# A change to a kernel

A Trainium2 kernel in Tile. Each change is traced through the code before it is run; then its result is given, and at the end why.

## The inputs

From the reference program:

~~~python
D_MODEL = 1024
BATCH = 1
SEQ = 2048
DEPTH = 1
DEC_BATCH = 8
DEC_SEQ = 4
PAST_LEN = 2048
PAGE_SIZE = 128
HEAD_DIM = 64
CONV_W = D_MODEL // 4
ATTN_W = D_MODEL // 2
MEM_W = D_MODEL // 4
ATTN_HEADS = ATTN_W // HEAD_DIM
MEM_HEADS = MEM_W // HEAD_DIM
CONV_GROUPS = CONV_W // HEAD_DIM
D_MIX = CONV_W + ATTN_W + MEM_W
CONV_WIDTH = 3
N_MEM = 256
DILATED_CONFIGS = ((128, 1), (512, 4), (2048, 16))
WINDOW_MAX = 2048
ATTN_BLOCK = 128
ALIBI_MAX = 8.0
RMS_EPS = 1e-6
SPLITS = (CONV_W, CONV_W, CONV_W, ATTN_W, ATTN_W, ATTN_W, MEM_W, D_MIX)
D_IN = sum(SPLITS)
kernel_name = "hymba_conv_dilated_alibi_memxattn_step"
F32 = jnp.float32
_drawn_inputs = setup_inputs
def setup_inputs(seed: int = 0) -> dict:
    key = jax.random.key(seed)
    ks = jax.random.split(key, 20)
    n_buf = min(WINDOW_MAX, PAST_LEN)
    nrm = jax.random.normal
    return {
        "x_prompt": nrm(ks[0], (BATCH, SEQ, D_MODEL), F32),
        "x_sample": nrm(ks[1], (DEC_BATCH, DEC_SEQ, D_MODEL), F32),
        "mem_prompt": nrm(ks[2], (BATCH, N_MEM, D_MODEL), F32),
        "cache_win_k": nrm(ks[3], (DEPTH, DEC_BATCH, n_buf, ATTN_HEADS, HEAD_DIM), F32),
        "cache_win_v": nrm(ks[4], (DEPTH, DEC_BATCH, n_buf, ATTN_HEADS, HEAD_DIM), F32),
        "cache_conv": nrm(ks[5], (DEPTH, DEC_BATCH, CONV_WIDTH - 1, CONV_W), F32),
        "cache_mem_k": nrm(ks[6], (DEPTH, DEC_BATCH, N_MEM, MEM_HEADS, HEAD_DIM), F32),
        "cache_mem_v": nrm(ks[7], (DEPTH, DEC_BATCH, N_MEM, MEM_HEADS, HEAD_DIM), F32),
        "g_in": 1.0 + 0.02 * nrm(ks[8], (DEPTH, D_MODEL), F32),
        "w_in": nrm(ks[9], (DEPTH, D_MODEL, D_IN), F32) * D_MODEL ** -0.5,
        "conv_w": nrm(ks[10], (DEPTH, CONV_WIDTH, CONV_W), F32) * CONV_WIDTH ** -0.5,
        "g_mem": 1.0 + 0.02 * nrm(ks[11], (DEPTH, D_MODEL), F32),
        "w_mem_kv": nrm(ks[12], (DEPTH, D_MODEL, 2 * MEM_W), F32) * D_MODEL ** -0.5,
        "w_out": nrm(ks[13], (DEPTH, D_MIX, D_MODEL), F32) * D_MIX ** -0.5,
        "g_final": 1.0 + 0.02 * nrm(ks[14], (D_MODEL,), F32),
    }
def setup_inputs(seed=0):
    import zlib
    import numpy as np
    out = dict(_drawn_inputs(seed))
    spreads = {}
    factors = {'g_mem': 8.025, 'g_final': 8.259}
    for name, (base, spread) in spreads.items():
        noise = np.random.default_rng([zlib.crc32(name.encode()), seed]).standard_normal(out[name].shape)
        drawn = base * np.exp(spread * noise) if base else spread * noise
        out[name] = __import__('jax').numpy.asarray(drawn.astype(out[name].dtype))
    for name, factor in factors.items():
        out[name] = (out[name] * factor).astype(out[name].dtype)
    return out
~~~

## The kernel

This version passes the check below. Parts that the changes do not touch are left out, as marked.

~~~python
from contextlib import ExitStack, contextmanager, nullcontext
import concourse.bass as bass
import concourse.tile as tile
from concourse import mybir
from concourse.masks import make_identity
from concourse._compat import with_exitstack
F = mybir.dt.float32
R = mybir.dt.float32r
BF = mybir.dt.bfloat16
I32 = mybir.dt.int32
AF = mybir.ActivationFunctionType
OP = mybir.AluOpType
AX = mybir.AxisListType
PSUM = bass.MemoryType.PSUM
DRAM = bass.MemoryType.DRAM
D = 1024
T = 2048
NS = 32
NR = T + NS
H = 8
HM = 4
# ... lines 22 to 27 stand in the diff
def ap_of(x, off, dims):
    return bass.AP(tensor=x.tensor, offset=x.offset + off, ap=dims)
def sample_attention(tc, stack, env):
    nc = tc.nc
    psP, psT, dqs, dmix = (env[k] for k in ("psA", "psQ", "dqs", "dmix"))
    ident, ones, pi, pf = (env[k] for k in ("ident", "ones", "pi", "pf"))
    ck, cv, cmk, cmv, s_k, s_v = (env[k] for k in ("ck", "cv", "cmk", "cmv", "s_k", "s_v"))
    sp = stack.enter_context(tc.tile_pool(name="smp", bufs=1, side="right", reuse_waits="tile"))
    def bits(name, shift, mask):
        t = sp.tile([128, 1], I32, name=name + "_i")
        o = sp.tile([128, 1], F, name=name)
        nc.vector.tensor_scalar(t, pi, shift, mask, op0=OP.arith_shift_right, op1=OP.bitwise_and)
        nc.vector.tensor_copy(o, t)
        return o
    def line(name, n, pattern):
        t = sp.tile([128, n], F, name=name)
        nc.gpsimd.iota(t, pattern=pattern, base=0, channel_multiplier=0, allow_small_or_imprecise_dtypes=True)
        return t
    j4 = line("j4", 4, [[1, 4]])
    dts = sp.tile([128, 4, 4], F, name="dts")
    tm = sp.tile([128, 4], F, name="tm")
    dj = sp.tile([128, 4], F, name="dj")
    nc.vector.tensor_scalar(dj, j4, pf, None, op0=OP.subtract)
    nc.vector.tensor_scalar(tm, dj, 0.0, BIG, op0=OP.is_gt, op1=OP.mult)
    nc.vector.scalar_tensor_tensor(dts[:, 0], dj, 128.0, tm, op0=OP.add, op1=OP.add)
    nc.vector.memset(tm, 0.0)
    nc.vector.tensor_scalar(tm, tm, pf, -4.0, op0=OP.add, op1=OP.mult)
    nc.vector.tensor_scalar(dts[:, 1], tm, 512.0, None, op0=OP.add)
    nc.vector.tensor_scalar(dts[:, 2], tm, 4.0, 2048.0, op0=OP.mult, op1=OP.add)
    ip = bits("ip", 0, 3)
    bp = bits("bp", 2, 31)
    nc.vector.tensor_scalar(dj, j4, ip, None, op0=OP.subtract)
    nc.vector.tensor_scalar(tm, dj, 0.0, BIG, op0=OP.is_lt, op1=OP.mult)
    nc.vector.tensor_add(dts[:, 3], dj, tm)
    mult = sp.tile([128, 4], F, name="mult")
    nc.vector.tensor_scalar(tm, dj, 0.0, None, op0=OP.is_ge)
    nc.vector.tensor_scalar(mult, dj, 0.0, 2.0, op0=OP.is_equal, op1=OP.mult)
    nc.vector.tensor_add(mult, mult, tm)
    bt = sp.tile([128, 4, 4, 8], F, name="bt")
    for h in range(H):
        nc.vector.tensor_scalar(bt[:, :, :, h], dts, -SLOPE[h], None, op0=OP.mult)
    other = line("other", 8, [[1, 8]])
    nc.vector.tensor_scalar(other, other, bp, -BIG, op0=OP.not_equal, op1=OP.mult)
# ... lines 71 to 73 left out
    nc.vector.tensor_scalar(hcol, hcol, hp, None, op0=OP.is_equal)
    sel = line("sel", 16, [[1, 16]])
    nc.vector.tensor_scalar(sel, sel, bjp, None, op0=OP.is_equal)
# ... lines 77 to 84 left out
    turn = [0]
    @contextmanager
    def pool():
        with tc.tile_pool(name="smpx", bufs=1, side="right", reuse_waits="tile") as p:
# ... lines 89 to 100 left out
    def attend(sc, nset, items_of, width, row0, mul):
        Rm = sp.tile([128, 8, 32], F, name="sR")
# ... lines 103 to 105 left out
        pt = psT.tile([128, 4, 128], F, name="qk")
        for hf in range(2):
# ... lines 108 to 110 left out
        pb = psT.tile([128, 4, 128], F, name="qk")
        for hf in range(2):
# ... lines 113 to 124 left out
        pl = psT.tile([128, 4, 128], F, name="qk")
        for hf in range(2):
# ... lines 127 to 130 left out
        for hf in range(2):
            po = psP.tile([128, 1024], F, name="acc")
# ... lines 133 to 145 left out
            pc = psT.tile([128, 4, 128], F, name="qk")
            nch = width // 128
            for cc in range(nch):
                nc.tensor.matmul(pc[:, cc, 0:16], om[:, cc * 128:(cc + 1) * 128], sel, start=(cc == 0), stop=True,
                                 skip_group_check=True)
# ... lines 151 to 235 left out
def tile_step(ctx, tc, x_prompt, x_sample, mem_prompt, ck, cv, cconv, cmk, cmv, g_in, w_in, conv_w,
# ... lines 237 to 239 left out
    cp = ctx.enter_context(tc.tile_pool(name="consts", bufs=1))
    dr = ctx.enter_context(tc.tile_pool(name="scratch", bufs=1, space=DRAM))
    psR = ctx.enter_context(tc.tile_pool(name="psR", bufs=1, space=PSUM))
    class Ring:
        def __init__(self, ids):
            self.ids, self.n = ids, 0
        def tile(self, shape, dtype, name=None):
            self.n += 1
            t = psR.tile([128, 512], dtype, name="b%d" % self.ids[self.n % len(self.ids)])
            if len(shape) == 3:
                return t.rearrange("p (a b) -> p a b", a=shape[1])
            if len(shape) == 4:
                return t.rearrange("p (a b c) -> p a b c", a=shape[1], b=shape[2])
            return t
    psP, psQ, psT = Ring((0, 1)), Ring((2, 3)), Ring((4, 5))
    psA = ctx.enter_context(tc.tile_pool(name="psA", bufs=1, space=PSUM))
# ... lines 256 to 262 left out
    dmix = dr.tile([1024, NR], F, name="dmix")
    dqs = dr.tile([NS, 768], F, name="dqs")
    ident = cp.tile([128, 128], F, name="ident")
# ... lines 266 to 275 left out
    memv = cp.tile([128, 2, HM * 64], F, name="memv")
# ... lines 277 to 291 left out
    def load_w(src, c0, lo_eng):
        hi = wp.tile([128, 8, 128], R, name="whi")
        lo = wp.tile([128, 8, 128], R, name="wlo")
        for a in range(0, 8, 4):
            raw = wp.tile([128, 4, 128], F, name="wraw")
# ... lines 297 to 306 left out
    NA = T // 2 + NS
    GROUPS = [("A", 0, 384), ("A", 384, 384), ("A", 768, 288), ("B", 0, 512), ("B", 512, 512)]
    hT = {}
# ... lines 310 to 324 left out
        for _ in proj_steps(*args):
# ... lines 326 to 352 left out
    hA = ctx.enter_context(tc.tile_pool(name="rowsA", bufs=1))
    hA2 = p0.enter_context(tc.tile_pool(name="rowsA2", bufs=1))
    wp = p0.enter_context(tc.tile_pool(name="weights", bufs=2))
    hT["A"] = [(hA2 if i else hA).tile([128, 2, 8, n], R, name="hA%d" % i) for i, n in enumerate((384, 384, NA - 768))]
    with ExitStack() as p1:
        hB = p1.enter_context(tc.tile_pool(name="rowsB", bufs=1, side="right"))
        hT["B"] = [hB.tile([128, 8, 1024], R, name="hB_" + s) for s in ("hi", "lo")]
        with ExitStack() as pv:
            wv = pv.enter_context(tc.tile_pool(name="wv", bufs=1, side="right"))
            wk = pv.enter_context(tc.tile_pool(name="work1", bufs=2, side="right"))
            def first_rms(xt):
                sq = wk.tile([128, D], BF, name="sq", bufs=1)
                parts = [wk.tile([128, 1], F, name="ss") for _ in range(2)]
                for k in range(2):
                    sl = slice(k * 512, (k + 1) * 512)
# ... lines 368 to 375 left out
            def norm_t(src, n, gt, hs, c0):
# ... lines 377 to 382 left out
                for k in range(2 if src is None else 1):
                    sl = slice(k * 512, (k + 1) * 512) if src is None else slice(0, D)
                    nc.vector.scalar_tensor_tensor(xt[:n, sl], xt[:n, sl], ss[:n], gt[:n, sl], op0=OP.mult, op1=OP.mult)
                hi, lo = hs
                for a in range(0, 8, 4):
                    pt = psT.tile([128, 4, 128], F, name="pt")
# ... lines 389 to 402 left out
            def values(rb, half, c0):
                if rb == 16:
                    c0 = NA - 128
                (hh, hl), p = rows_at(half, c0)
                ps = psP.tile([128, 512], F, name="pp")
                mm3(ps, lambda d: hh[:, d, p:p + 128], lambda d: hl[:, d, p:p + 128], lambda d: wvh[:, d], lambda d: wvl[:, d])
                vt = wk.tile([128, 512], F, name="vt", bufs=1)
                if rb < 16:
                    nc.vector.tensor_copy(vt, ps)
                    nc.sync.dma_start(pv_r[rb], vt)
                else:
                    nc.vector.tensor_copy(vt[96:], ps[96:])
                    nc.sync.dma_start(s_v[0].rearrange("b s h e -> (b s) (h e)"), vt[96:])
            r0 = rows(0)
            for i in range(4):
                raw = f32(wp.tile([128, 8, 128], R, name=("whi", "wlo")[i % 2])).rearrange("p (a b) c -> p a (b c)", a=2)
# ... lines 419 to 424 left out
            def memory():
# ... lines 426 to 430 left out
                for ct in range(4):
# ... lines 432 to 438 left out
                    if ct < 2:
                        mh, ml = mt[:, 256:512], mt[:, 512:768]
# ... lines 441 to 444 left out
                    pt = psT.tile([128, 4, 128], F, name="pt")
# ... lines 446 to 452 left out
                    dst = (p_mk if ct < 2 else p_mv)[0, 0].rearrange("(a p) h e -> p a (h e)", p=128)
# ... lines 454 to 468 left out
        zw = p0.enter_context(tc.tile_pool(name="zw", bufs=2, reuse_waits="tile"))
        kw = p1.enter_context(tc.tile_pool(name="kw", bufs=1, side="right", reuse_waits="tile"))
        def q_out(pr, qraw):
            for q in range(4):
                part = qraw[:, 512 * q:512 * q + 512]
                hi = zw.tile([128, 512], R, name="ehi")
                lo = zw.tile([128, 512], R, name="elo")
# ... lines 476 to 481 left out
            pt = psT.tile([128, 4, 128], F, name="pt")
# ... lines 483 to 507 left out
        def k_out(pr, kraw):
            for q in range(4):
                part = kraw[:, 512 * q:512 * q + 512]
                hi = zw.tile([128, 512], R, name="ehi")
                lo = zw.tile([128, 512], R, name="elo")
# ... lines 513 to 517 left out
                pt = psT.tile([128, 4, 128], F, name="pt")
# ... lines 519 to 524 left out
            pt = psT.tile([128, 4, 128], F, name="pt")
# ... lines 526 to 549 left out
        for c in range(2):
# ... lines 551 to 566 left out
            nc.vector.tensor_scalar(y[:, :T], u[:, :T], w[2], None, op0=OP.mult)
            def tap(k, yo, ui):
                nc.vector.scalar_tensor_tensor(yo, ui, w[k], yo, op0=OP.mult, op1=OP.add)
            tap(1, y[:, 128:T], u[:, :T - 128])
            tap(0, y[:, 256:T], u[:, :T - 256])
# ... lines 572 to 575 left out
            pt = psT.tile([128, 4, 128], F, name="pt")
            nc.tensor.transpose(pt[:, 0, :16], ccs[:, c * 128:(c + 1) * 128], ident[:16, :16])
            nc.vector.tensor_copy(us[:, :, 0:2], pt[:, 0, :16].rearrange("p (b k) -> p b k", k=2))
            nc.vector.tensor_copy(us[:, :, 2:6], u[:, T:].rearrange("p (b k) -> p b k", k=4))
            ys = y[:, T:].rearrange("p (b k) -> p b k", k=4)
            nc.vector.tensor_scalar(ys, us[:, :, 2:6], w[2], None, op0=OP.mult)
# ... lines 582 to 586 left out
            nc.vector.tensor_copy(uc[:, 17:18], u[:, T - 1:T])
            pt = psT.tile([128, 4, 128], F, name="pt")
            nc.tensor.transpose(pt[:18, 0], uc, ident)
            un = kw.tile([18, 128], F, name="un")
            nc.scalar.activation(un, pt[:18, 0], AF.Copy)
            nc.sync.dma_start(s_cv[0].rearrange("b k c -> (b k) c")[:, c * 128:(c + 1) * 128], un[:16])
            nc.sync.dma_start(p_cv[0, 0][:, c * 128:(c + 1) * 128], un[16:18])
            def ev_cb(ps, half, o, n):
                for a, cc, m in split_cols(half, o, n):
                    nc.vector.tensor_mul(y[:, cc:cc + m], y[:, cc:cc + m], ps[:, a:a + m])
                for a, cc, m in split_cols(half, o, n):
                    nc.sync.dma_start(dmix[c * 128:(c + 1) * 128, cc:cc + m], y[:, cc:cc + m])
# ... lines 599 to 604 left out
            return proj_steps(wcol, W0["z"] + ct * 128, lambda ps, half, o, n: ev_z(ps, half, o, n, ct), halves, nc.gpsimd,
                              wz if ct >= 6 else None)
        wz = {}
        for ct in range(8):
            for _ in z_proj(ct, "AB" if ct < 8 - ZL else "B"):
                pass
        env = dict(locals())
        with tc.high_priority(1700):
            sample_attention(tc, p1, env)
    def z_last():
        steps = [z_proj(ct, "A") for ct in range(8 - ZL, 8)]
        for g in range(3):
            for x in steps:
                next(x)
                yield
            if g == 0:
                units[1].load_qk()
    p2 = ctx.enter_context(ExitStack())
    wk = p2.enter_context(tc.tile_pool(name="work2", bufs=2, side="right", reuse_waits="tile"))
# ... lines 624 to 629 stand in the diff
        def tile(self, shape, dtype, name=None):
            if name in ("ks", "qh", "ql"):
                i = ("ks", "qh", "ql").index(name)
                return hT["A"][0].rearrange("p s c n -> p (s c n)")[:, T * i:T * i + T]
# ... lines 634 to 642 stand in the diff
        return qh, ql
    parts_ = [None, None]
    dmax = [dr.tile([64, 32], F, name="dmax%d" % i) for i in range(2)]
    psQ, psT = Ring((2, 3, 4)), Ring((5,))
    class Maxima:
        def __init__(self, turn, Rm, n):
            if parts_[turn] is None:
                parts_[turn] = keys[turn].tile([128, 64, 5], F, name="mparts")
                nc.gpsimd.memset(parts_[turn], -BIG)
            self.parts, self.Rm, self.n, self.d = parts_[turn], Rm, n, dmax[turn]
        def add(self, out, scores):
            nc.vector.tensor_reduce(out, scores, axis=AX.X, op=OP.max, apply_transpose=True)
        def finish(self, half):
            sl = slice(32 * half, 32 * half + 32)
            m = wk.tile([128, 32], F, name="mx")
            nc.vector.tensor_reduce(m, self.parts[:, sl, 0:self.n], axis=AX.X, op=OP.max)
            pt = psT.tile([128, 4, 128], F, name="pt")
            nc.tensor.transpose(pt[:32, 0], m, ident)
            mc = wk.tile([32, 32], F, name="mc")
            nc.vector.tensor_reduce(mc, pt[:32, 0].rearrange("p (q c) -> p c q", q=4), axis=AX.X, op=OP.max)
            nc.sync.dma_start(self.d[sl], mc)
            nc.sync.dma_start(self.Rm[:, 1024 * half:1024 * half + 1024], ap_of(self.d, 1024 * half, [[0, 128], [1, 1024]]))
    class Sums:
        def __init__(self):
            self.ps = psP.tile([128, 4, 128], F, name="pp")
            self.first = [True] * 4
        def add(self, g, c0, n, weights, last=False):
            out = self.ps.rearrange("p a b -> p (a b)")[32 * g:32 * g + 32, c0:c0 + n]
            if weights.ndim == 3:
                out = out.rearrange("p (x y) -> p x y", y=weights.shape[2])
            nc.tensor.matmul(out, ones32, weights, start=self.first[g], stop=last, skip_group_check=True)
            self.first[g] = False
# ... lines 675 to 677 left out
    def finish_head(o_sb, sums, row, at):
        rx = wk.tile([128, 16, 64], F, name="rx", bufs=1)
        ls = rx[:, 0:8].rearrange("p (a b) c -> p a (b c)", a=4)
        with tc.high_priority(700):
            nc.scalar.activation(ls.rearrange("p a (J b) -> p a J b", b=8),
                                 sums.ps.rearrange("p x y -> p (x y)").rearrange("p (J a b) -> p a J b", a=4, b=8), AF.Copy)
        yield at
        pt = psP.tile([128, 4, 128], F, name="pp")
        for a in range(4):
            nc.tensor.transpose(pt[:, a], ls[:, a], ident)
        rl = wk.tile([128, 16], F, name="rl")
        with tc.high_priority(700):
            nc.vector.reciprocal(rl.rearrange("p (a g) -> p a g", g=4), pt[:, :, 0::32])
            mark["spread"] = nc.scalar.activation(rx, rl.unsqueeze(2).to_broadcast([128, 16, 64]), AF.Copy)
        for k in range(2):
            yield at + 0.24 + 0.04 * k
            pb = psP.tile([128, 4, 128], F, name="pp")
            for i in range(4):
                c = 8 * k + 2 * i
                nc.tensor.transpose(pb[:, i], rx[:, c:c + 2].rearrange("p a e -> p (a e)"), ident)
            nc.vector.tensor_mul(o_sb[:, 4 * k:4 * k + 4], o_sb[:, 4 * k:4 * k + 4], pb)
        for g in range(2):
            dst = dmix[row:row + 64, :T].rearrange("p (r g b) -> p g r b", g=2, b=128)[:, g]
            nc.sync.dma_start(dst, o_sb[g * 64:(g + 1) * 64])
    def qk(out, keys, a, b):
        nc.tensor.matmul(out, keys, a, start=True, stop=False)
        nc.tensor.matmul(out, keys, b, start=False, stop=True)
    def biased(S, dt, sl, ps):
        nc.vector.scalar_tensor_tensor(S, dt, sl, ps, op0=OP.mult, op1=OP.add)
    class Head:
        def __init__(self, h, turn):
            self.h, self.turn, self.kr = h, turn, None
        def load_qk(self):
            h, kp = self.h, keys[self.turn]
            self.ks = kp.tile([128, T], R, name="ks")
            nc.sync.dma_start(f32(self.ks[0:64]), dk_hi[h * 64:(h + 1) * 64])
            nc.sync.dma_start(f32(self.ks[64:128]), dk_lo[h * 64:(h + 1) * 64])
            self.q = q_load(h * 64, self.turn)
        def load_v(self):
            vp = vals[self.turn]
            v1 = vp.tile([128, 16, 64], F, name="v1")
            v2 = vp.tile([128, 4, 4, 64], F, name="v2")
            v3 = vp.tile([128, 16, 64], F, name="v3")
            vsrc = p_v[0, 0, :, self.h, :]
            nc.sync.dma_start(v3, vsrc.rearrange("(b r) e -> b r e", r=16))
            for r4 in range(4):
                nc.sync.dma_start(v2[:, r4], vsrc.rearrange("(j k r) e -> r k j e", r=4, k=128)[r4])
            nc.sync.dma_start(v1, vsrc.rearrange("(j k) e -> k j e", k=128))
            self.v = v1, v2, v3
        def regroup(self, d, parts):
            if self.kr is None:
                self.kr = keys[self.turn].tile([128, T], R, name="kr")
# ... lines 730 to 732 left out
        def scores(self):
            sl = -SLOPE[self.h]
            kp, vp = keys[self.turn], vals[self.turn]
            ks, (qh, ql) = self.ks, self.q
            kr = self.kr
            qh4 = qh.rearrange("p (r u) -> p r u", r=4)
            ql4 = ql.rearrange("p (r u) -> p r u", r=4)
            Rm = vp.tile([128, T], F, name="Rm")
            S3 = vp.tile([128, 4, 16, 32], F, name="S3")
            SS = vp.tile([128, 16, 4, 2, 32], F, name="SS")
            self.Rm, self.S1, self.S2, self.S3 = Rm, SS, [], S3
            mx = self.mx = Maxima(self.turn, Rm, 5)
            parts = mx.parts.rearrange("p (r J) s -> p r J s", r=4)
            d3 = dt3.rearrange("p (J b) -> p J b", b=8)
            for rp in range(8):
                r4, a0 = rp // 2, 2 * (rp % 2)
                ps = psQ.tile([128, 2, 256], F, name="qk")
# ... lines 750 to 760 left out
            for jq in range(4):
                S = SS[:, 4 * jq:4 * jq + 4]
                for jp in range(2):
                    ps = psQ.tile([128, 2, 256], F, name="qk").rearrange("p j (r J c) -> p j r J c", r=4, J=2)
# ... lines 765 to 782 left out
            for r4 in range(4):
                S = vp.tile([128, 4, 8, 32], F, name="S", bufs=4)
                self.S2.append(S)
                for jp in range(2):
                    ps = psQ.tile([128, 2, 256], F, name="qk").rearrange("p j (J c) -> p j J c", c=32)
# ... lines 788 to 804 left out
        def values(self):
            S1, S2, S3 = self.S1, self.S2, self.S3
            mr = self.Rm.rearrange("p (r J c) -> p r J c", r=4, c=32)
            v1, v2, v3 = self.v
            po = psA.tile([128, 2, 512], F, name="acc")
            po4 = po.rearrange("p R (J a b) -> p R a J b", a=4, b=8)
            sums = Sums()
# ... lines 812 to 815 left out
            def weights2(r4):
                S = S2[r4]
# ... lines 818 to 829 left out
            self.mx.finish(1)
            weights3(1)
            for r4 in range(2, 4):
                weights2(r4)
            for jq in range(4):
                S = S1[:, 4 * jq:4 * jq + 4]
# ... lines 836 to 838 left out
                nc.gpsimd.tensor_sub(S[:, :, :, 0], S[:, :, :, 0], own)
                nc.gpsimd.tensor_sub(S[:, :n, :, 1], S[:, :n, :, 1], nxt)
                w = nc.scalar.activation(S[:, :n], S[:, :n], AF.Exp)
                if jq == 1:
                    mark["weights"] = w
                if n < 4:
                    nc.scalar.activation(S[:, 3, :, 0], S[:, 3, :, 0], AF.Exp)
            def products2(rh):
                for j in range(4):
                    n = 256 if j < 3 else 128
                    for g in range(2):
                        r4 = 2 * rh + g
                        pv(rh, g, po[:, rh, 128 * j:128 * j + n], v2[:, r4, j], S2[r4][:, j, 0:n // 32].rearrange("p J c -> p (J c)"))
            def products3(rh):
                for a in range(4):
                    for g in range(2):
                        r = 4 * a + 2 * rh + g
                        pv(rh, g, po4[:, rh, a], v3[:, r], S3[:, 2 * rh + g, :, 8 * a:8 * a + 8])
            yield 0.60
            products2(0)
            yield 0.65
            products3(0)
            yield 0.68
            products3(1)
            for g in range(4):
                sums.add(g, 0, 512, S3[:, g].rearrange("p J c -> p (J c)"))
            yield 0.77
            products2(1)
            yield 0.80
            for g in range(4):
                sums.add(g, 0, 512, S2[g][:, :, 0:4].rearrange("p j J c -> p j (J c)"))
            for g in range(4):
                sums.add(g, 128, 384, S2[g][:, 0:3, 4:8].rearrange("p j J c -> p j (J c)"))
            for jq in range(4):
                yield (0.84, 0.91, 0.97, 1.05)[jq]
                for j in range(4 * jq, 4 * jq + 4):
                    m = 2 if j < 15 else 1
                    for rh in range(2):
                        for g in range(2):
                            pv(rh, g, po[:, rh, 32 * j:32 * j + 32 * m], v1[:, j],
                               S1[:, j, 2 * rh + g, 0:m].rearrange("p J c -> p (J c)"), last=(j == 15))
            o_sb = wk.tile([128, 8, 128], F, name="osb", bufs=1)
            o_v = o_sb.rearrange("p (a r) (J b) -> p r a J b", r=2, b=8)
            for rh in range(2):
                nc.scalar.activation(o_v[:, rh], po4[:, rh], AF.Copy)
            yield 1.12
            for g in range(4):
                sums.add(g, 32, 480, S1[:, 0:15, g, 1])
# ... lines 887 to 947 stand in the diff
        while a or b:
            if a and (not b or done >= 0):
                with tc.high_priority(350):
                    a = next(first, "end") != "end"
                done -= n2
            elif b:
                b = next(second, "end") != "end"
                done += n1
    streams = []
    def advance(to):
        while True:
            due = [x for x in streams if x[0] <= to]
            if not due:
                return
            x = min(due, key=lambda y: y[0])
            place = next(x[1], None)
            if place is None:
                streams.remove(x)
            else:
                x[0] = place - x[2]
    def period(scores, n, values):
        streams.append([0.0, values, 0.0])
        for i in range(n):
            advance(i / n)
            with tc.high_priority(350):
                next(scores, None)
        with tc.high_priority(350):
            for _ in scores:
                pass
        advance(1.0)
# ... lines 978 to 991 stand in the diff
        units[n + 1].load_qk()
        for k in range(2):
            yield 0.37 + 0.09 * k
            with behind("spread"):
# ... lines 996 to 1001 stand in the diff
                units[n + 1].regroup(16, (2 * k, 2 * k + 1))
    def periods(first, last, n):
        for i in range(first, last):
            streams.append([0.0, loads(i), 0.0])
# ... lines 1006 to 1038 stand in the diff
    nc.sync.dma_start(gf, ap_of(g_final, 0, [[0, 128], [1, D]]))
    class Rows:
        def __init__(self, rb, banks):
            self.rb, self.banks = rb, banks
            self.n, self.c0 = (128, rb * 128) if rb < 16 else (NS, T)
            self.mx = ow.tile([128, 8, 128], F, name="mx", bufs=2)
            self.zt = ow.tile([128, 8, 128], F, name="zg", bufs=2)
            self.mh = ow.tile([128, 8, 128], R, name="mh")
            self.ml = ow.tile([128, 8, 128], R, name="ml")
            self.xt = ow.tile([128, D], F, name="xo", bufs=3)
            self.ps = [b() for b in banks]
            self.count = 0
        def load(self):
            n, c0 = self.n, self.c0
            nc.sync.dma_start(self.zt[:, :, :n], dz.rearrange("(c p) n -> p c n", p=128)[:, :, c0:c0 + n])
            nc.sync.dma_start(self.xt[:n], xr[self.rb] if self.rb < 16 else xs)
        def part(self, a, b):
            n, c0 = self.n, self.c0
            mx, zt, mh, ml = (t[:, a:b] for t in (self.mx, self.zt, self.mh, self.ml))
            nc.sync.dma_start(mx[:, :, :n], dmix.rearrange("(c p) n -> p c n", p=128)[:, a:b, c0:c0 + n])
            nc.vector.tensor_mul(mx[:, :, :n], mx[:, :, :n], zt[:, :, :n])
            if n < 128:
                nc.vector.memset(mx[:, :, n:], 0.0)
            nc.scalar.activation(mh, mx, AF.Copy)
            nc.vector.tensor_sub(ml, mx, f32(mh))
        def products(self, chunks):
            for k in range(2):
                sl = slice(k * 512, (k + 1) * 512)
                for d in chunks:
                    first, last = d == CH[0], d == CH[-1]
                    for i, (l, r) in enumerate(((self.mh, woh), (self.ml, woh), (self.mh, wol))):
                        nc.tensor.matmul(self.ps[k], l[:, d], r[d][:, sl], start=first and i == 0, stop=last and i == 2)
                    yield
        def products_and_finish(self):
            xt, parts = self.xt, []
            for k in range(2):
                sl = slice(k * 512, (k + 1) * 512)
                for d in CH:
                    for i, (l, r) in enumerate(((self.mh, woh), (self.ml, woh), (self.mh, wol))):
                        nc.tensor.matmul(self.ps[k], l[:, d], r[d][:, sl], start=d == CH[0] and i == 0,
                                         stop=d == CH[-1] and i == 2)
                nc.vector.tensor_add(xt[:, sl], xt[:, sl], self.ps[k])
                sq = ow.tile([128, D], BF, name="sq", bufs=1)
                ss = ow.tile([128, 1], F, name="ss")
                nc.scalar.activation(sq[:, sl], xt[:, sl], AF.Square, accum_out=ss)
                parts.append(ss)
            ss = parts[1]
            nc.vector.tensor_add(ss, ss, parts[0])
            nc.vector.tensor_scalar(ss, ss, 1.0 / D, EPS, op0=OP.mult, op1=OP.add)
            nc.gpsimd.tensor_tensor(ss, ss, nhalf, op=OP.pow)
            for k in range(2):
                sl = slice(k * 512, (k + 1) * 512)
                nc.vector.scalar_tensor_tensor(xt[:, sl], xt[:, sl], ss, gf[:, sl], op0=OP.mult, op1=OP.mult)
                nc.sync.dma_start(yr[self.rb][:, sl], xt[:, sl])
        def finish(self):
            n, xt = self.n, self.xt
            for k in range(2):
                sl = slice(k * 512, (k + 1) * 512)
                nc.vector.tensor_add(xt[:n, sl], xt[:n, sl], self.ps[k][:n])
            ss = rms(xt, n, ow)
            nc.vector.scalar_tensor_tensor(xt[:n], xt[:n], ss[:n], gf[:n], op0=OP.mult, op1=OP.mult)
            nc.sync.dma_start(yr[self.rb] if self.rb < 16 else y_s.rearrange("b s d -> (b s) d"), xt[:n])
    def wide(ring):
        return lambda: ring.tile([128, 512], F)
    bq, bt_, bp = wide(Ring((2, 3))), wide(Ring((4, 5))), wide(Ring((0, 1)))
    early = []
    def all_of(r):
        r.load()
        r.part(0, 8)
        yield from r.products(CH)
        r.finish()
    def first_rows():
        yield from all_of(Rows(16, [bq, bq]))
        for rb, b in ((0, bt_), (1, bq)):
            r = Rows(rb, [b, b])
            early.append(r)
# ... lines 1115 to 1121 stand in the diff
        for _ in r.products(CH[7:]):
            pass
        r.finish()
    for rb in range(2, 15):
        for _ in all_of(Rows(rb, [bp, bp])):
            pass
    r = Rows(15, [bp, bp])
    r.load()
    r.part(0, 8)
    r.products_and_finish()
_INS = ['x_prompt', 'x_sample', 'mem_prompt', 'cache_win_k', 'cache_win_v', 'cache_conv', 'cache_mem_k', 'cache_mem_v',
        'g_in', 'w_in', 'conv_w', 'g_mem', 'w_mem_kv', 'w_out', 'g_final']
_OUTS = [(1, 2048, 1024), (8, 4, 1024), (1, 1, 2048, 8, 64), (1, 1, 2048, 8, 64), (1, 1, 2, 256), (1, 1, 256, 4, 64),
         (1, 1, 256, 4, 64), (1, 8, 4, 8, 64), (1, 8, 4, 8, 64), (1, 8, 2, 256)]
def kernel(**inputs):
    import numpy as _np
    import concourse.bacc as _bacc
    import concourse.tile as _tile
    from concourse import mybir as _mybir
    from concourse.bass_utils import run_bass_kernel_spmd as _run
    nc = _bacc.Bacc("TRN2", target_bir_lowering=False, num_devices=1)
    arrays, args = {}, []
    for name in _INS:
        a = _np.ascontiguousarray(inputs[name])
        arrays[f"in_{name}_dram"] = a
        args.append(nc.dram_tensor(f"in_{name}_dram", a.shape, _mybir.dt.from_np(a.dtype), kind="ExternalInput").ap())
    for i, shape in enumerate(_OUTS):
        args.append(nc.dram_tensor(f"out_{i}_dram", shape, F, kind="ExternalOutput").ap())
# ... lines 1150 to 1153 left out
~~~

## The check

Each version is built for the chip and then run in the instruction-level simulator with its race detector on. The run must end, and the outputs must be finite and agree with the reference within bounds. A version can fail by a data race, a semaphore race, a deadlock, NaN or inf, wrong values, a read of memory that it has not written, or a refusal by the build. The simulator fills memory that was never written with NaN and refuses most reads of bytes that still belong to an earlier tile. Tile gives a tile its slot at its first write; tiles of one tag take their slots in the order in which the code first writes them, while other ready work may be reordered; a deadlock over slots is found when the kernel is built.

## Change 1, to the kernel above

~~~diff
--- before.py
+++ after.py
@@ -22,6 +22,7 @@
 BIG = 1.0e30
 ZL = 2
 EPS = 1e-6
+EARLY = (0, 1, 2)
 SLOPE = [2.0 ** -(h + 1) for h in range(H)]
 def f32(ap):
     return ap.bitcast(F)
@@ -624,6 +625,7 @@
     vals, keys = [None, None], [None, None]
     p2v = ctx.enter_context(ExitStack())
     p2q = ctx.enter_context(ExitStack())
+    p2k = ctx.enter_context(ExitStack())
     vals[0] = p2v.enter_context(tc.tile_pool(name="vals0", bufs=1, side="right", reuse_waits="tile"))
     keys[0] = p2q.enter_context(tc.tile_pool(name="keys0", bufs=1, side="right", reuse_waits="tile"))
     class Keys1:
@@ -634,9 +636,9 @@
             return self.pool.tile(shape, dtype, name=name)
     keys[1] = Keys1()
     d1 = dt1.rearrange("p (r J c) -> p r J c", r=4, J=2)
-    def q_load(row, turn):
-        qh = keys[turn].tile([128, T], R, name="qh")
-        ql = keys[turn].tile([128, T], R, name="ql")
+    def q_load(row, turn, hi="qh", lo="ql"):
+        qh = keys[turn].tile([128, T], R, name=hi)
+        ql = keys[turn].tile([128, T], R, name=lo)
         for g in range(2):
             nc.sync.dma_start(f32(qh[g * 64:(g + 1) * 64]), dq_hi[row:row + 64])
             nc.sync.dma_start(f32(ql[g * 64:(g + 1) * 64]), dq_lo[row:row + 64])
@@ -887,61 +889,75 @@
             for g in range(4):
                 sums.add(g, 0, 512, S1[:, :, g, 0], last=True)
             yield from finish_head(o_sb, sums, 256 + self.h * 64, 1.21)
+    psM, psMQ = Ring((4, 5)), Ring((2, 3))
     class MemHead:
-        def __init__(self, h, turn):
-            self.h, self.turn = h, turn
+        def __init__(self, h):
+            self.h = h
         def load_qk(self):
-            h = self.h
-            self.q = q_load(512 + h * 64, self.turn)
-            self.mk = mk = keys[self.turn].tile([128, T], R, name="ks").rearrange("p (a b) -> p a b", b=128)[:, 0:2]
+            h, k = self.h, self.h % 2
+            self.q = q_load(512 + h * 64, 0, *(("ks", "kr") if k else ("qh", "ql")))
+            self.mk = mk = keys[0].tile([128, 2, 128], R, name="mk%d" % k)
             nc.sync.dma_start(f32(mk[0:64]).rearrange("p a b -> p (a b)"), dmk_hi[h * 64:(h + 1) * 64])
             nc.sync.dma_start(f32(mk[64:128]).rearrange("p a b -> p (a b)"), dmk_lo[h * 64:(h + 1) * 64])
-        def load_v(self):
-            pass
+            self.P, self.PT = {}, {}
         def regroup(self, d, parts):
             pass
-        def scores(self):
-            vp, mk, (qh, ql) = vals[self.turn], self.mk, self.q
-            Rm = vp.tile([128, T], F, name="Rm")
-            mx = Maxima(self.turn, Rm, 2)
-            S = {}
-            for hf in range(2):
-                for kb in range(2):
-                    S[kb, hf] = vp.tile([128, 8, 128], F, name="S", bufs=4)
-                for q in range(2):
-                    for kb in range(2):
-                        ps = psQ.tile([128, 4, 128], F, name="qk")
-                        c = 1024 * hf + 512 * q
-                        qk(ps, mk[:, kb], qh[:, c:c + 512], ql[:, c:c + 512])
-                        nc.scalar.activation(S[kb, hf][:, 4 * q:4 * q + 4], ps, AF.Copy)
-                    yield
-                for kb in range(2):
-                    mx.add(mx.parts[:, 32 * hf:32 * hf + 32, kb], S[kb, hf].rearrange("p r (x c) -> p (r x) c", c=32))
-            self.S, self.Rm = S, Rm.rearrange("p (r b) -> p r b", b=128)
-            for hf in range(2):
-                mx.finish(hf)
-                yield
-        def values(self):
-            h, S, Rm = self.h, self.S, self.Rm
-            po = psA.tile([128, 2, 512], F, name="acc")
-            sums = Sums()
-            o_sb = wk.tile([128, 8, 128], F, name="osb", bufs=1)
-            o_v = o_sb.rearrange("p (a r) (J b) -> p r a J b", r=2, b=8)
-            for hf in range(2):
-                for kb in range(2):
-                    nc.gpsimd.tensor_sub(S[kb, hf], S[kb, hf], Rm[:, 8 * hf:8 * hf + 8])
-                    nc.scalar.activation(S[kb, hf], S[kb, hf], AF.Exp)
-                yield 0.25 + 0.4 * hf
-                for kb in range(2):
-                    for g in range(2):
-                        nc.tensor.matmul(po[g * 64:(g + 1) * 64, hf], memv[:, kb, h * 64:(h + 1) * 64],
-                                         S[kb, hf][:, 4 * g:4 * g + 4].rearrange("p x y -> p (x y)"),
-                                         start=(kb == 0), stop=(kb == 1), skip_group_check=True)
-                nc.scalar.activation(o_v[:, hf], po[:, hf].rearrange("p (J a b) -> p a J b", a=4, b=8), AF.Copy)
+        def weights(self, G):
+            qh, ql = self.q
+            mk = self.mk.rearrange("p a b -> p (a b)")
+            P = self.P[G] = vals[0].tile([128, 4, 8, 32], F, name="S", bufs=4).rearrange("p t a b -> p t (a b)")
+            m, l = wk.tile([128, 4], F, name="mm"), wk.tile([128, 4], F, name="ml")
+            for i in range(2):
+                ps = psMQ.tile([128, 2, 256], F, name="qk")
+                for k in range(2):
+                    c = 512 * G + 256 * i + 128 * k
+                    nc.tensor.matmul(ps[:, k], qh[:, c:c + 128], mk, start=True, stop=False)
+                    nc.tensor.matmul(ps[:, k], ql[:, c:c + 128], mk, start=False, stop=True)
+                nc.vector.tensor_reduce(m[:, 2 * i:2 * i + 2], ps, axis=AX.X, op=OP.max)
+                nc.vector.tensor_scalar(m[:, 2 * i:2 * i + 2], m[:, 2 * i:2 * i + 2], -1.0, None, op0=OP.mult)
+                for k in range(2):
+                    t = 2 * i + k
+                    nc.scalar.activation(P[:, t], ps[:, k], AF.Exp, bias=m[:, t:t + 1], accum_out=l[:, t:t + 1])
+            nc.vector.reciprocal(l, l)
+            if G % 2:
+                for t in range(4):
+                    nc.vector.tensor_scalar(P[:, t], P[:, t], l[:, t:t + 1], None, op0=OP.mult)
+            else:
+                nc.gpsimd.tensor_mul(P, P, l.unsqueeze(2).to_broadcast([128, 4, 256]))
+        def turn(self, G):
+            if G == 0:
+                self.PT[0] = vals[0].tile([128, 4, 16, 32], F, name="S3").rearrange("p g a b -> p g (a b)")
+            elif G == 2:
+                self.PT[1] = vals[0].tile([128, T], F, name="Rm").rearrange("p (g b) -> p g b", g=4)
             for kb in range(2):
-                for r4 in range(4):
-                    sums.add(r4, 0, 512, S[kb, r4 // 2][:, 4 * (r4 % 2):4 * (r4 % 2) + 4].rearrange("p x y -> p (x y)"), last=kb == 1)
-            yield from finish_head(o_sb, sums, 768 + h * 64, 1.2)
+                pt = psM.tile([128, 4, 128], F, name="pt")
+                for t in range(4):
+                    nc.tensor.transpose(pt[:, t], self.P[G][:, t, 128 * kb:128 * kb + 128], ident)
+                out = self.PT[G // 2][:, 2 * (G % 2) + kb].rearrange("p (a b) -> p a b", b=128)
+                if kb:
+                    nc.vector.tensor_copy(out, pt)
+                else:
+                    nc.scalar.activation(out, pt, AF.Copy)
+        def values(self, hf):
+            h = self.h
+            if hf == 0:
+                if h % 2:
+                    self.o_sb = vals[0].tile([128, 4, 4, 64], F, name="v2").rearrange("p (x a) c b -> p (x a c b)", x=2)
+                else:
+                    self.o_sb = vals[0].tile([128, 16, 64], F, name="v1").rearrange("p a b -> p (a b)")
+                self.o_sb = self.o_sb.rearrange("p (r b) -> p r b", b=128)
+            po = psM.tile([128, 512], F, name="pt")
+            for kb in range(2):
+                for g in range(2):
+                    nc.tensor.matmul(po[g * 64:(g + 1) * 64], memv[:, kb, h * 64:(h + 1) * 64], self.PT[hf][:, 2 * g + kb],
+                                     start=(kb == 0), stop=(kb == 1), skip_group_check=True)
+            o_v = self.o_sb.rearrange("p (a r) (J b) -> p r a J b", r=2, b=8)
+            nc.scalar.activation(o_v[:, hf], po.rearrange("p (J a b) -> p a J b", a=4, b=8), AF.Copy)
+            if hf:
+                row = 768 + h * 64
+                for g in range(2):
+                    dst = dmix[row:row + 64, :T].rearrange("p (r g b) -> p g r b", g=2, b=128)[:, g]
+                    nc.sync.dma_start(dst, self.o_sb[g * 64:(g + 1) * 64])
     def interleave(first, second, n1, n2):
         a = b = True
         done = 0
@@ -978,14 +994,14 @@
         for x in streams:
             x[0] -= 1.0
             x[2] += 1.0
-    units = [Head(h, h % 2) for h in range(H)] + [MemHead(h, h % 2) for h in range(HM)]
+    units = [Head(h, h % 2) for h in range(H)] + [MemHead(h) for h in range(HM)]
     units[0].load_qk()
     units[0].load_v()
     units[0].regroup(16, range(4))
     interleave(units[0].scores(), z_last(), 24, 3 * ZL)
     p0.close()
     vals[1] = ctx.enter_context(tc.tile_pool(name="vals1", bufs=1, reuse_waits="tile"))
-    keys[1].pool = p2q.enter_context(tc.tile_pool(name="keys1", bufs=1, reuse_waits="tile"))
+    keys[1].pool = p2k.enter_context(tc.tile_pool(name="keys1", bufs=1, reuse_waits="tile"))
     units[1].regroup(16, range(4))
     def loads(n):
         yield 0.2
@@ -996,6 +1012,10 @@
                 units[n].regroup(4, (2 * k, 2 * k + 1))
             if k == 0:
                 units[n].load_v()
+        if n == H - 1:
+            yield 0.6
+            units[H + 1].load_qk()
+            return
         for k in range(2):
             yield 0.72 + 0.14 * k
             with behind("weights"):
@@ -1006,33 +1026,46 @@
             period(units[i].scores(), n, units[i - 1].values())
     with tc.manual_schedule(engines={mybir.EngineType.PE, mybir.EngineType.SP}):
         periods(1, H, 24)
-    periods(H, len(units) - 1, 6)
-    advance(9.0)
-    with tc.high_priority(350):
-        for _ in units[-1].scores():
-            pass
+        p2k.close()
+        CH = range(8)
+        woh, wol = {}, {}
+        room = [hT["A"][0].rearrange("p s c n -> p (s c n)")[:, D * i:D * i + D] for i in range(6)]
+        def load_wo(pool, chunks):
+            for d in chunks:
+                for x in (woh, wol):
+                    x[d] = room.pop() if room else pool.tile([128, D], R, name="wo%d" % (2 * d + (x is wol)))
+            for d in chunks:
+                for k in range(2):
+                    raw = pool.tile([128, 512], F, name="woraw", bufs=2)
+                    sl = slice(k * 512, (k + 1) * 512)
+                    nc.sync.dma_start(raw, w_out[0][d * 128:(d + 1) * 128, sl])
+                    nc.scalar.activation(woh[d][:, sl], raw, AF.Copy)
+                    (nc.gpsimd if (2 * d + k) % 4 < 1 else nc.vector).tensor_sub(wol[d][:, sl], raw, f32(woh[d][:, sl]))
+                    yield
+        wo1 = ctx.enter_context(tc.tile_pool(name="wo1", bufs=1, reuse_waits="tile"))
+        lw = load_wo(wo1, EARLY)
+        streams.append([0.0, units[H - 1].values(), 0.0])
+        mem = units[H:]
+        for n in range(4 * HM + 3):
+            advance(0.09 * n)
+            if n < 4 * HM:
+                mem[n // 4].weights(n % 4)
+            if n in (4, 8):
+                mem[n // 4 + 1].load_qk()
+            if n >= 5:
+                next(lw, None)
+            if 2 <= n < 4 * HM + 2:
+                mem[(n - 2) // 4].turn((n - 2) % 4)
+            if n >= 4 and n % 2 == 0:
+                mem[(n - 4) // 4].values((n - 4) // 2 % 2)
+        advance(9.0)
     p2q.close()
     wo = ctx.enter_context(tc.tile_pool(name="wo", bufs=1, reuse_waits="tile"))
-    CH = range(8)
-    woh, wol = {}, {}
-    room = [hT["A"][0].rearrange("p s c n -> p (s c n)")[:, D * i:D * i + D] for i in range(6)]
-    for d in reversed(CH):
-        woh[d] = room.pop() if d < 3 else wo.tile([128, D], R, name="woh%d" % d)
-        wol[d] = room.pop() if d < 3 else wo.tile([128, D], R, name="wol%d" % d)
-    def load_wo():
-        for d in CH:
-            for k in range(2):
-                raw = wo.tile([128, 512], F, name="woraw", bufs=4)
-                sl = slice(k * 512, (k + 1) * 512)
-                nc.sync.dma_start(raw, w_out[0][d * 128:(d + 1) * 128, sl])
-                nc.scalar.activation(woh[d][:, sl], raw, AF.Copy)
-                (nc.gpsimd if (2 * d + k) % 4 < 1 else nc.vector).tensor_sub(wol[d][:, sl], raw, f32(woh[d][:, sl]))
-                yield
     with tc.high_priority(100):
-        lw = load_wo()
-        for _ in range(8):
-            next(lw)
-    interleave(units[-2].values(), lw, 6, 16)
+        for _ in lw:
+            pass
+        for _ in load_wo(wo, [d for d in CH if d not in EARLY]):
+            pass
     p2v.close()
     ow = ctx.enter_context(tc.tile_pool(name="ow", bufs=2, side="right", reuse_waits="tile"))
     gf = ow.tile([128, D], F, name="gf", bufs=1)
@@ -1115,7 +1148,8 @@
             r.load()
             r.part(0, 7)
             yield from r.products(CH[:7])
-    interleave(units[-1].values(), first_rows(), 6, 80)
+    for _ in first_rows():
+        pass
     for r in early:
         r.part(CH[-1], CH[-1] + 1)
     for r in early:
~~~

### Trace

1. Hunks in the diff's order.
 - `EARLY` is added.
 - Stack `p2k` is added and takes the `keys1` pool.
 - `q_load` gains the tag names `hi`, `lo`.
 - `MemHead` is rewritten. It uses tags `qh/ql` or `ks/kr` and new `mk0/mk1` in `keys[0]`; `S`, `S3`, `Rm`, `v1`, `v2` in `vals[0]`; `mm`, `ml` in `wk`; PSUM tags `b2/b3` and `b4/b5`.
 - `loads(7)` adds a load of `units[9]` and returns early.
 - The main loop closes `p2k`, opens `wo1`, loads three chunks of `w_out` into `room`, and pipelines 19 trips.
 - The `wo` pool then holds the other five chunks. `first_rows` runs alone.

2. Query buffers. `loads(7)` first reaches `units[n + 1].load_qk()`, which is memory head 0 in `qh/ql/mk0`, then at 0.6 head 1 in `ks/kr/mk1`. `keys[0]` last served attention head 6, whose `scores()` were written in the period before. Head 2 loads at n=4, after `weights` of head 0 ended at n=3. Head 3 loads at n=8, after head 1 ended at n=7. Each overwrite comes later in code than the last reader, so the slot waits point backward. All four tags fit [128, 2048] R.

3. Operands of `weights`. Stationary `qh[:, c:c+128]` holds q_hi in both 64-row halves, moving `mk` is [128, 256] with k_hi over k_lo. The two matmuls add q_hi(k_hi+k_lo) and q_lo(k_hi+k_lo), the sum of the old `qk` with the operands swapped, so rows are queries. Two groups share one bank: k=0 takes start, then ends, before k=1 starts. The Trainium skill's PSUM page says that `first_mm` clears bits and not data, so the finished half stays. Largest c is 512·3+256+128=1920, ending at 2048.

4. Softmax. `m` is the row maximum over 256 keys, negated, and given as bias; `accum_out` fills `l[:, t]` for t=0..3. All four columns exist before `reciprocal(l, l)`. G odd scales on Vector, G even on GpSimd with `l` broadcast to [128, 4, 256]; every operand is SBUF, so GpSimd never touches PSUM. Normalising before the value product replaces `finish_head`.

5. Slots of `S` (4). At trip n, `weights` writes P number n and `turn` reads number n-2. Three are live, so a fourth slot suffices. For n=0..3 the slots belonged to attention head 6's `S2`. Its last reads stand after place 0.80, and `advance(1.0)` of period 7 has traced them. No cycle results.

6. `S3`, `Rm`. Head 0 writes PT[0] at n=2,3, read by `values(0)` at n=4, after `turn`. PT[1] is written at n=4,5 and read at n=6, where (6-4)//2%2=1. The next PT[0] starts at n=6 and has its last reader at n=4. Last trip n=18: (18-4)//4=3 and hf=1, with `turn` finished at n=17. The index `2*(G%2)+kb` written equals `2*g+kb` read, with G=2·hf+g, so query columns 1024·hf+512·g agree with the old layout.

7. `v1`, `v2` as output. Could attention head 6 still need `v1`? Its j=12..15 products stand at place 1.05, shifted to 0.05, and run at n=1. Head 0 first writes `v1` at n=4. Head 1 takes `v2` at n=8, and `v2` readers ended before 0.80. Head 2 reuses `v1` at n=12, after the store traced at n=6. Both reshape to 1024 elements, then [128, 8, 128].

8. PSUM. `po` writes partitions 0-63 and 64-127 for kb=0, then kb=1. The groups are open together but in different quadrants, which the same page calls independent. The old rings used tags b2..b5 as well; shared tags are slots of one pool, and every holder is evacuated inside its own call. Attention head 7 holds `acc` and one of b0/b1, and no memory head uses those, so fixed PE order does not block.

9. Weights. `room` has 6·1024=6144 elements, exactly 2·8·384. Three chunks with two halves use all six slices. They overlay `ks/qh/ql` of attention head 7, read only in its `scores` and `regroup`, which were traced earlier. `lw` steps from n=5 to n=10 give six loads. Later names run wo6..wo15, ten tiles, none in `room`. All of `woh[0..7]`, `wol[0..7]` exist before `Rows` use them. Left-side sum: before 40+8 KiB; now 4+40+4 KiB, equal. `keys[0]` grows by 2 KiB; the total there cannot be formed.

10. Closing `p2k`. Which tiles of `keys1` are still needed? `kr` is read in attention `scores` only. But `parts_[1]` is `keys[turn].tile(..., name="mparts")`, and `values()` contains `self.mx.finish(1)`, which reads `self.parts`. For attention head 7 that call is traced at n=2, after `p2k.close()`. So there is a read of a tile whose pool has been closed.

11. Does another tile overwrite it first? `kr` is 8 KiB and is written first (`regroup` precedes the first `Maxima`), suggesting `mparts` at bytes 8192..9471. `wo1` holds only `woraw`, 2·2048=4096 bytes, first written at n=5, after the read in code. `wo` begins near 4096, so wo6 would cover 4096..8191 and wo7 8192..12287. wo7 is `wol[3]`, written by Vector, since (2·3+k)%4 is 2 or 3; the reduce is also Vector and far earlier. Releases depend on all accessors of a tile, which would include this late one. The bytes are intact on the printed layout; a builder refusal or an early release could turn it into a fault, and no printed line shows either.

12. Pool order. `keys1` is the top of the left side when closed, then `wo1` and `wo`; on the right `keys0` closes before `vals0`. Nesting holds.

13. Weighing: indices, slots, PSUM groups and layouts close. The riskiest access is `finish(1)` of attention head 7 on `mparts` after `p2k.close()`; it is held by the accessor-based release and by `woraw` being first written at n=5 after it. The forecast is a pass, with a real residue on that access.

Verdict before the run: it passes the check (chance of passing: 62 in 100).

### Result

The version passed the check. It also gave the right result on a Trainium2 chip.

## Why change 1 passed

A near version read memory that it had not written, or went out of bounds:

~~~text
RuntimeError: Attempt to read data for sbuf tensor Rm_9737 (id: 963) accessed memory that's potentially conflicting with
  - Rm_8698 (line 742, id: 898)
~~~

From that version to this one:

~~~diff
--- before.py
+++ after.py
@@ -900,5 +900,5 @@
             nc.sync.dma_start(f32(mk[0:64]).rearrange("p a b -> p (a b)"), dmk_hi[h * 64:(h + 1) * 64])
             nc.sync.dma_start(f32(mk[64:128]).rearrange("p a b -> p (a b)"), dmk_lo[h * 64:(h + 1) * 64])
-            self.P = {}
+            self.P, self.PT = {}, {}
         def regroup(self, d, parts):
             pass
@@ -927,12 +927,12 @@
         def turn(self, G):
             if G == 0:
-                self.PT = vals[0].tile([128, 4, 16, 32], F, name="S3").rearrange("p g a b -> p g (a b)")
+                self.PT[0] = vals[0].tile([128, 4, 16, 32], F, name="S3").rearrange("p g a b -> p g (a b)")
             elif G == 2:
-                self.PT = vals[0].tile([128, T], F, name="Rm").rearrange("p (g b) -> p g b", g=4)
+                self.PT[1] = vals[0].tile([128, T], F, name="Rm").rearrange("p (g b) -> p g b", g=4)
             for kb in range(2):
                 pt = psM.tile([128, 4, 128], F, name="pt")
                 for t in range(4):
                     nc.tensor.transpose(pt[:, t], self.P[G][:, t, 128 * kb:128 * kb + 128], ident)
-                out = self.PT[:, 2 * (G % 2) + kb].rearrange("p (a b) -> p a b", b=128)
+                out = self.PT[G // 2][:, 2 * (G % 2) + kb].rearrange("p (a b) -> p a b", b=128)
                 if kb:
                     nc.vector.tensor_copy(out, pt)
@@ -950,5 +950,5 @@
             for kb in range(2):
                 for g in range(2):
-                    nc.tensor.matmul(po[g * 64:(g + 1) * 64], memv[:, kb, h * 64:(h + 1) * 64], self.PT[:, 2 * g + kb],
+                    nc.tensor.matmul(po[g * 64:(g + 1) * 64], memv[:, kb, h * 64:(h + 1) * 64], self.PT[hf][:, 2 * g + kb],
                                      start=(kb == 0), stop=(kb == 1), skip_group_check=True)
             o_v = self.o_sb.rearrange("p (a r) (J b) -> p r a J b", r=2, b=8)
~~~

The easiest place to break is trip n=4. The loop runs `turn` before `values`. For memory head 0, `turn(2)` therefore allocates the `Rm` tile and fills blocks 0 and 1, and only then does `values(0)` read the weights of the first half. That first half lies in `S3`, written by `turn(0)` and `turn(1)` at n=2 and 3. `self.PT[G // 2]` and `self.PT[hf]` keep both tiles reachable, so `values(0)` reads `S3` and `values(1)` at n=6 reads `Rm`, complete after n=5.

The near version kept one attribute. `self.PT = vals[0].tile([128, T], F, name="Rm")` at G=2 replaced `S3`, so `values(0)` read `self.PT[:, 2 * g + kb]` from the new `Rm`. Its blocks 2 and 3 (g=1) are written only by `turn(3)` at n=5. Those bytes still belonged to the earlier tile. The message names `Rm_9737` against `Rm_8698`; the latter is likely attention head 6's `Rm` from `scores`, the last attention user of `vals[0]`.

The deciding rule is the code's call order together with the simulator's refusal to read bytes of an earlier tile. The wrong values the near version would also have given are not run.

The trace in hindsight. The forecast was right. Step 6 decided it: `PT[0]` is written at n=2 and 3 and read at n=4 "after `turn`", while `PT[1]` is written at n=4 and 5 and read at n=6. Those trips recount correctly, and they show the two entries live together, though the step does not say that a single attribute would fail. Step 13 instead named the `mparts` read after `p2k.close()` as the riskiest. The passing version has that late read, and the pass settles it for this build, as does the chip result for this schedule. Step 11 placed `mparts` and `wo7` at bytes by a guess about pool layout. The `keys0` total in step 9 could not be formed; the build accepted it.

To carry over. When a rewrite pipelines stages through attributes of an object, list for each trip which stage reassigns an attribute before a later stage reads it, and check that the reader gets the tile filled for it.
